# A change to a kernel

A Trainium2 kernel in raw Bass. Each change is traced through the code before it is run; then its result is given, and at the end why.

## The inputs

From the reference program:

~~~python
D_MODEL = 1024
BATCH = 1
SEQ = 1024
DEPTH = 2
GRID_W = 64
CTX_LEN = 256
N_EVEN = (DEPTH + 1) // 2
N_ODD = DEPTH // 2
NORM_EPS = 1e-6
CONV_WIDTH = D_MODEL // 2
CONV_TAPS = 3
RWKV_HEAD = 64
RWKV_HEADS = (D_MODEL // 2) // RWKV_HEAD
RWKV_WIDTH = RWKV_HEADS * RWKV_HEAD
DECAY_LORA = 64
ICLR_LORA = 64
RWKV_GN_EPS = 64e-5
A_COLS = 4 * CONV_WIDTH
RWKV_SHIFT_COLS = 3 * RWKV_WIDTH + DECAY_LORA + ICLR_LORA
RWKV_SPLITS = (RWKV_WIDTH, 2 * RWKV_WIDTH, 3 * RWKV_WIDTH, 3 * RWKV_WIDTH + DECAY_LORA)
EV_PROJ = A_COLS + RWKV_SHIFT_COLS + RWKV_WIDTH
EV_MIX = CONV_WIDTH + RWKV_WIDTH
MLA_HEADS = 8
QK_NOPE = 128
QK_ROPE = 64
V_HEAD = 128
Q_LORA = 384
KV_LORA = 256
MLA_WIDTH = MLA_HEADS * V_HEAD
Z_OFF = Q_LORA + KV_LORA + QK_ROPE
OD_PROJ = Z_OFF + MLA_WIDTH
SM_SCALE = (QK_NOPE + QK_ROPE) ** -0.5
ROPE_THETA = 10000.0
ROPE_PAIRS = QK_ROPE // 4
Q_BLOCK = 128
_first_inputs = first_inputs
_narrow_inputs = first_inputs
DEPTH_2 = 1
MIX_WIDTH = D_MODEL
def setup_inputs(seed=0):
    out = dict(first_inputs(seed))
    for name, value in second_inputs(seed + 1).items():
        if name != "x":
            out[name + "_2"] = value
    return out
def setup_inputs(seed=0):
    import zlib
    import numpy as np
    out = dict(_drawn_inputs(seed))
    spreads = {}
    factors = {}
    for name, (base, spread) in spreads.items():
        noise = np.random.default_rng([zlib.crc32(name.encode()), seed]).standard_normal(out[name].shape)
        drawn = base * np.exp(spread * noise) if base else spread * noise
        out[name] = jnp.asarray(drawn.astype(out[name].dtype))
    for name, factor in factors.items():
        out[name] = (out[name] * factor).astype(out[name].dtype)
    return out
~~~

## The kernel

This version passes the check below. Parts that the changes do not touch are left out, as marked.

~~~python
from contextlib import ExitStack
import concourse.bass as bass
from concourse import mybir
import numpy as np
F32 = mybir.dt.float32
F32R = mybir.dt.float32r
ALU = mybir.AluOpType
ACT = mybir.ActivationFunctionType
AX = mybir.AxisListType.X
P = 128
BANK = 512
D = 1024
# ... lines 13 to 19 left out
CH = 64
# ... lines 21 to 34 left out
    at, plan = 0, {}
# ... lines 36 to 56 left out
    ring.tiles = tiles
# ... lines 58 to 76 left out
    at, n = COL[name]
# ... lines 78 to 105 left out
def phase_start(g, x, ring, late):
    nc = g.nc
    NP, NW = FIRST_PAIRS, 5
# ... lines 109 to 112 left out
    done, rowed, turned, placed, biased = (g.sem(f"ada_{x}") for x in ("done", "rows_copied", "turned", "placed", "biased"))
    squares, sums, logs, rs_ready, normed = (g.sem(f"start_{x}") for x in ("squares", "sums", "logs", "rs", "normed"))
    scb, sc, prod = late.scb, late.sc, late.prod
    with ExitStack() as ctx:
# ... lines 117 to 121 left out
        acc = ctx.enter_context(nc.psum_tensor("ada_ps", [2, NP * P], F32))
        back = ctx.enter_context(nc.psum_tensor("ada_back", [P, BANK], F32))
        ps = ctx.enter_context(nc.psum_tensor("start_ps", [P, 3, BANK], F32))
        late_acc = ctx.enter_context(nc.psum_tensor("late_ps", [2, BANK], F32))
# ... lines 126 to 130 left out
        with nc.Block() as block:
# ... lines 132 to 231 left out
            def _(dve):
# ... lines 233 to 239 left out
                def norm(i):
                    o, n = GROUPS[i]
                    dve.wait_ge(rs_ready, i + 1)
                    for k in range(0, KD, 4):
                        xk = x[:, k:k + 4, o:o + n]
                        nc.vector.tensor_tensor(xk, xk, rs[:, o:o + n].unsqueeze(1).broadcast_to([P, 4, n]), ALU.mult).then_inc(normed, 1)
# ... lines 246 to 271 left out
def phase_even_inputs(g, h, x_rows, ring, late):
# ... lines 273 to 277 left out
    at = {(KIND[n], nth[n]): n for n in range(N)}
# ... lines 279 to 281 left out
    tables, done = (g.sem(f"ev_{x}") for x in ("tables", "done"))
    full, high, low = (g.sem(f"ev_{x}") for x in ("full_rows", "high_rows", "low_rows"))
    rowed, turned, placed, biased = (g.sem(f"late_{x}") for x in ("rows_copied", "turned", "placed", "biased"))
    ready, scaled, shift_in, both, mixed, tanh = (g.sem(f"ev_{x}") for x in ("ready", "scaled", "shift_in", "both", "mixed", "tanh"))
# ... lines 286 to 297 left out
    with ExitStack() as ctx:
        def sb(name, shape, dt=F32):
            return ctx.enter_context(nc.sbuf_tensor(f"ev_{name}", shape, dt))
# ... lines 301 to 307 left out
        ps = ctx.enter_context(nc.psum_tensor("ev_ps", [P, 2, NG, BANK], F32))
        aux = [ctx.enter_context(nc.psum_tensor(f"ev_aux{x}", [P, BANK], F32)) for x in range(2)]
# ... lines 310 to 312 left out
        with nc.Block() as block:
# ... lines 314 to 352 left out
            def _(pe):
# ... lines 354 to 384 left out
                def late_tiles(first, last):
                    for j in range(first, last):
# ... lines 387 to 670 left out
                    clamp(p, 2)
                    dve.wait_ge(rs, p + 1)
                    stt(out=kk[:], in0=mk[:], scalar=kk1024[:, p:p + 1], in1=L[:], op0=ALU.mult, op1=ALU.mult).then_inc(kk_done, 1)
                    decay(p, 0)
                    directed(p, 0)
                    shift("v", p)
                    decay(p, 1)
                    n = at["gc", p]
                    dve.wait_ge(u_out, NG * (p + 1))
                    for b, (o, m) in enumerate(GROUPS):
                        q = seg_of[b][1]
                        dve.wait_ge(done, NG * n + b + 1)
                        tt(pad[:, q:q + m], ps[:, n % 2, b, 0:m], res[:, o:o + m], ALU.mult).then_inc(cu, 1)
                    dve.wait_ge(cu, NG * (p + 1))
                    wc = [col(g, "conv_w", 4 * tap + p) for tap in range(3)]
                    ts(tmp[:], pad[:, 0:W_], wc[0], None, ALU.mult).then_inc(y, 1)
                    for tap in (1, 2):
                        dve.wait_ge(y, 3 * p + tap)
                        stt(out=tmp[:], in0=pad[:, tap:tap + W_], scalar=wc[tap], in1=tmp[:], op0=ALU.mult, op1=ALU.add).then_inc(y, 1)
                    directed(p, 1)
                    tt(t1[:], kd[:, 0], kd[:, 1], ALU.add).then_inc(ksum, 1)
                    dve.wait_ge(ksum, p + 1)
                    stt(out=t1[:], in0=t1[:], scalar=col(g, "r_k", p), in1=mr[:], op0=ALU.mult, op1=ALU.mult).then_inc(rksum, 1)
                    n = at["gb", p]
                    dve.wait_ge(y, 3 * p + 3)
                    for b, (o, m) in enumerate(GROUPS):
                        q = seg_of[b][1]
                        dve.wait_ge(done, NG * n + b + 1)
                        tt(res[:, o:o + m], ps[:, n % 2, b, 0:m], tmp[:, q - 1:q - 1 + m], ALU.mult).then_inc(byb, 1)
                    dve.wait_ge(z_out, NG * (p + 1))
                    dve.wait_ge(byb, NG * (p + 1))
                    tt(res[:], res[:], tmp[:, 0:T], ALU.mult).then_inc(gated, 1)
                    for c, (o, m) in enumerate(CH3):
                        dve.wait_ge(bon_mm, 3 * p + c + 1)
                        tt(t1[:, o:o + m], aux[c % 2][:, 0:m], mv[:, o:o + m], ALU.mult).then_inc(bon_out, 1)
        close_ring(g, ring)
        g.live += [*late.loaded, late.even, late.odd]
LEVELS = (2, 4, 8, 16)
@phase
def phase_scan(g):
    nc = g.nc
    NL = len(LEVELS)
    NB = T // P
# ... lines 714 to 721 stand in the diff
    yst = {(d, b): g.sem(f"sc_stored{d}{b}") for d in range(2) for b in range(2)}
    levels_ready = g.sem("sc_level_masks")
    consts, zeroed = g.sem("sc_consts"), g.sem("sc_zeroed")
    def done(eng, x, d, n, r=None):
        k = reps.get(x, 1)
        eng.wait_ge(S[x, d], n * k + (k if r is None else r + 1))
    def first_token(d, n):
        if d == 0:
            return P * n
        return P * (NBC - 1 - n) if n < NBC else CTX + P * (NB - 1 - n)
    HEADS = [(p, h) for h in range(2) for p in range(4)]
    ORDER = [(0, 1), (1, 0)]
    half = lambda x: slice(64 * x, 64 * x + 64)
    with ExitStack() as ctx:
        def sb(name, shape):
            return ctx.enter_context(nc.sbuf_tensor(f"sc_{name}", shape, F32))
        ar, bk, vt = sb("ar", [P, 3, 2, 4, 2, P]), sb("bk", [P, 2, 2, 4, 2, P]), sb("vt", [P, 2, 2, 4, P])
        mB, mK = sb("mB", [P, 2, 2, 8, 2, CH]), sb("mK", [P, 2, 2, 8, 2, CH])
# ... lines 740 to 751 stand in the diff
                def load(n):
                    for d in range(2):
                        at = first_token(d, n)
                        if n >= 3:
                            done(sp, "YS", d, n - 3)
                        sp.dma_start(ar[:, n % 3, d].rearrange("c p k t -> c (p k) t"),
                                     g.arT[d].rearrange("c p k t -> c (p k) t")[:, :, at:at + P]).then_inc(ld[d, n % 2], 16)
                        if n >= 2:
                            done(sp, "trBK", d, n - 2)
                        sp.dma_start(bk[:, n % 2, d].rearrange("c p k t -> c (p k) t"),
                                     g.bkT[d].rearrange("c p k t -> c (p k) t")[:, :, at:at + P]).then_inc(ld[d, n % 2], 16)
                        sp.dma_start(vt[:, n % 2, d], g.vT[:, :, at:at + P]).then_inc(ld[d, n % 2], 16)
                def store(n):
                    for d in range(2):
                        at = first_token(d, n)
                        done(sp, "y", d, n)
                        sp.dma_start(g.yT[d][:, :, at:at + P], y[:, n % 2, d]).then_inc(yst[d, n % 2], 16)
                load(0)
                for dst, src in ((m1, "m1"), (mx, "mx"), (lm, "lm"), (hm, "hm"), (am, "am"), (eye, "eye32")):
                    sp.dma_start(dst[:], g.ins[src]).then_inc(consts, 16)
                load(1)
                for n in range(NB + 1):
                    if n >= 1:
                        store(n - 1)
                    if n + 2 < NB:
                        load(n + 2)
                for d in range(2):
                    for b in range(2):
                        sp.wait_ge(yst[d, b], 16 * (NB // 2))
            @block.tensor
            def _(pe):
                mm = nc.tensor.matmul
                def settle():
                    pe.nop(nofuse=True)
                def gram(n, x):
                    for d in range(2):
                        if x == 0:
                            pe.wait_ge(ld[d, n % 2], 48 * (n // 2 + 1))
                            if n:
                                done(pe, "Pev", d, n - 1)
                                done(pe, "zf", d, n - 1)
                        else:
                            done(pe, "mB", d, n)
                        settle()
                        for p in range(4):
                            for q in range(2):
                                for h in range(2):
                                    r, c = half(h), half(q)
                                    last = mm((bA, bB)[h][d][c, 128 * p:128 * p + 128], bk[r, n % 2, d, p, x, c], ar[r, n % 3, d, p, :, c],
                                              start=True, stop=True)
                        last.then_inc(S[("gB", "gK")[x], d], 2)
                def turn_v(n):
                    for d in range(2):
                        done(pe, "mK", d, n, 0)
                        for p in range(4):
                            last = nc.tensor.transpose(bA[d][:, 128 * p:128 * p + 128], vt[:, n % 2, d, p], g.ident[:])
                        last.then_inc(S["trV", d], 1)
                def turn_bk(n, x):
                    for d in range(2):
                        if x == 0:
                            done(pe, "mK", d, n, 1)
                        else:
                            done(pe, "Vev", d, n)
                        for p in range(4):
                            last = nc.tensor.transpose((bB, bA)[x][d][:, 128 * p:128 * p + 128], bk[:, n % 2, d, p, x], g.ident[:])
                        last.then_inc(S["trBK", d], 1)
                def mask_v(n):
                    for d in range(2):
                        done(pe, "Vev", d, n)
                        done(pe, "BKev", d, n, 0)
                        settle()
                        for j, (p, h) in enumerate(HEADS):
                            for q in range(2):
                                c = half(q)
                                last = mm(bB[d][c, 64 * j:64 * j + 64], mK[c, n % 2, d, j, 0],
                                          V[c, n % 2, d, 128 * p + 64 * h:128 * p + 64 * h + 64], start=True, stop=True)
                        last.then_inc(S["MV", d], 1)
                def level_p(n, l):
                    for d in range(2):
# ... lines 831 to 853 stand in the diff
                        done(pe, "X", d, n, NL)
                        settle()
                        a, o = (0, 1) if d == 0 else (1, 0)
                        for j in range(8):
                            for q in range(2):
                                ra, ro = 64 * q + 32 * a, 64 * q + 32 * o
                                last = mm(bA[d][ro:ro + 32, 32 * j:32 * j + 32], mB[ra:ra + 32, n % 2, d, j, 0, 32 * o:32 * o + 32],
                                          X[ra:ra + 32, d, j], start=True, stop=True, tile_position=(ra, ro))
                        last.then_inc(S["lastP", d], 1)
                def last_z(n):
                    for d in range(2):
                        done(pe, "Pev", d, n)
                        settle()
                        a, o = (0, 1) if d == 0 else (1, 0)
                        for j in range(8):
                            for q in range(2):
                                ra, ro = 64 * q + 32 * a, 64 * q + 32 * o
                                last = mm(bB[d][ra:ra + 32, 32 * j:32 * j + 32], P5[ro:ro + 32, d, j], Z[ro:ro + 32, d, j],
                                          start=True, stop=True, tile_position=(ro, ra))
                        last.then_inc(S["lastZ", d], 1)
                def state_w(n, e):
                    if n or e:
                        m, f = (n, 0) if e else (n - 1, 1)
                        for d in range(2):
                            done(pe, "snew", d, m, f)
                            done(pe, "y1", d, m, f)
                            done(pe, "y", d, m, f)
                    else:
                        pe.wait_ge(zeroed, 1)
                    settle()
                    for p in range(4):
                        for h in range(2):
                            for d in range(2):
                                o, c = 256 * h + 64 * p, half(ORDER[d][e])
                                last = mm((bC, bD)[h][d][c, o:o + 64], ar[half(h), n % 3, d, p, 0, c], St[half(h), d, p], start=True, stop=True)
                                if p == 3 and h == 1:
                                    last.then_inc(S["W", d], 1)
                def state_u(n, e):
                    for d in range(2):
                        done(pe, "Wev", d, n, 2 * e + 1)
                        if e == 0:
                            done(pe, "zf", d, n)
                    settle()
                    for j in range(8):
                        for d in range(2):
                            o, c = slice(64 * j, 64 * j + 64), half(ORDER[d][e])
                            last = mm(bC[d][c, o], Zf[c, n % 2, d, j], W[c, d, o], start=True, stop=True)
                            if j == 7:
                                last.then_inc(S["U", d], 1)
                def state_ys(n, e):
                    b = n % 2
                    for d in range(2):
                        done(pe, "Uev", d, n, e)
                    settle()
                    for p in range(4):
                        for x in (2, 3, 0, 1):
                            for h in range(2):
                                for d in range(2):
                                    c, r, j = half(ORDER[d][e]), half(h), 4 * h + p
                                    o, ov = half(j), half(2 * p + h)
                                    at = 64 * p + (256 if x >= 2 else 0)
                                    lhs, rhs = ((U[c, d, o], mB[c, b, d, j, 1]), (V[c, b, d, ov], mK[c, b, d, j, 1]),
                                                (Bt[c, b, d, 0, ov], U[c, d, o]), (Bt[c, b, d, 1, ov], V[c, b, d, ov]))[x]
                                    mm(bD[d][r, at:at + 64], lhs, rhs, start=x % 2 == 0, stop=x % 2 == 1)
                    for p in range(4):
                        for h in range(2):
                            for d in range(2):
                                c, r = half(ORDER[d][e]), half(h)
                                last = mm(bC[d][r, 64 * p:64 * p + 64], St[r, d, p], ar[r, n % 3, d, p, 1, c], start=True, stop=True)
                                if p == 3 and h == 1:
                                    last.then_inc(S["YS", d], 1)
                pe.wait_ge(consts, 96)
                for n in range(NB + 1):
                    new, old = n < NB, n >= 1
                    if new:
                        gram(n, 0)
                    if old:
                        state_w(n - 1, 0)
                    if new:
                        gram(n, 1)
                    if old:
                        state_u(n - 1, 0)
                    if new:
                        turn_v(n)
                        turn_bk(n, 0)
# ... lines 939 to 946 stand in the diff
                    if new:
                        level_z(n, 0)
                        level_p(n, 1)
                    if old:
                        state_u(n - 1, 1)
                    if new:
                        level_z(n, 1)
                        level_p(n, 2)
                    if old:
                        state_ys(n - 1, 1)
                    if new:
                        level_z(n, 2)
                        level_p(n, 3)
                        level_z(n, 3)
                        last_p(n)
                        last_z(n)
            @block.gpsimd
            def _(pool):
                pool.wait_ge(consts, 96)
                for n in range(NB):
                    for d in range(2):
                        done(pool, "mB", d, n)
                        if n:
                            done(pool, "P", d, n - 1, NL - 1)
                        nc.gpsimd.tensor_tensor(mD[:, d], mB[:, n % 2, d, :, 0], hm[:].unsqueeze(1).broadcast_to([P, 8, CH]),
                                                ALU.mult).then_inc(S["blocks", d], 1)
            @block.vector
            def _(dve):
                tt, stt = nc.vector.tensor_tensor, nc.vector.scalar_tensor_tensor
                flat = lambda t: t.rearrange("s j c -> s (j c)")
                def masked(n, x, h):
                    for d in range(2):
                        done(dve, ("gB", "gK")[x], d, n, h)
                        tt((mB, mK)[x][:, n % 2, d, 4 * h:4 * h + 4].rearrange("s j k t -> s j (k t)"),
                           (bA, bB)[h][d][:].rearrange("s (j c) -> s j c", j=4),
                           m1[:, d].rearrange("s k t -> s (k t)").unsqueeze(1).broadcast_to([P, 4, 2 * CH]),
                           ALU.mult).then_inc(S[("mB", "mK")[x], d], 1)
                def base(n):
                    for d in range(2):
                        done(dve, "diag", d, n)
                        tt(Z[:, d], dg[:, d], mx[:, d, 1].unsqueeze(1).broadcast_to([P, 8, 32]), ALU.mult).then_inc(S["z0", d], 1)
                    for d in range(2):
                        done(dve, "z0", d, n)
                        tt(Z[:, d], Z[:, d], eye[:].unsqueeze(1).broadcast_to([P, 8, 32]), ALU.add).then_inc(S["Zbase", d], 1)
                    for d in range(2):
                        done(dve, "Zbase", d, n)
                        nc.vector.transpose(flat(X[:, d]), flat(Z[:, d])).then_inc(S["X", d], 1)
                def level_mask(n, l):
# ... lines 995 to 1007 stand in the diff
                    for d in range(2):
                        tt(Zf[:, n % 2, d].rearrange("s j (a c) -> s j a c", a=2), Z[:, d].unsqueeze(2).broadcast_to([P, 8, 2, 32]),
                           hm[:].rearrange("s (a c) -> s a c", a=2).unsqueeze(1).broadcast_to([P, 8, 2, 32]), ALU.mult).then_inc(S["zdiag", d], 1)
                def inverse_corner(n):
                    for d in range(2):
                        o = 32 * (1 - d)
                        done(dve, "zdiag", d, n)
                        done(dve, "lastZ", d, n)
                        z = Zf[:, n % 2, d, :, o:o + 32]
                        stt(out=z, in0=bB[d][:, 0:256].rearrange("s (j c) -> s j c", j=8), scalar=am[:, d:d + 1], in1=z,
                            op0=ALU.mult, op1=ALU.add).then_inc(S["zf", d], 1)
                def state_w(n, e):
                    for d in range(2):
                        c = half(ORDER[d][e])
                        done(dve, "W", d, n, e)
                        if e == 0:
                            done(dve, "MVev", d, n)
                        for h in range(2):
                            o = slice(256 * h, 256 * h + 256)
                            tt(W[c, d, o], (bC, bD)[h][d][c, o], MV[c, n % 2, d, o], ALU.add).then_inc(S["Wev", d], 1)
                def state_s(n, e):
                    for d in range(2):
                        done(dve, "YS", d, n, e)
                        tt(tmp[:, d].rearrange("c p i -> c (p i)"), St[:, d].rearrange("c p i -> c (p i)"),
                           bD[d][:, 256:512], ALU.add).then_inc(S["stmp", d], 1)
                    for d in range(2):
                        pc = g.PC[:, d, first_token(d, n) // CH + ORDER[d][e]]
                        done(dve, "stmp", d, n, e)
                        tt(St[:, d], tmp[:, d], pc.unsqueeze(2).broadcast_to([P, 4, CH]), ALU.mult).then_inc(S["snew", d], 1)
                def output(n, e):
                    for d in range(2):
                        yq = y[:, n % 2, d, :, half(ORDER[d][e])]
                        done(dve, "y1", d, n, e)
                        tt(yq, bD[d][:, 0:256].rearrange("c (p t) -> c p t", p=4), yq, ALU.add).then_inc(S["y", d], 1)
                nc.vector.memset(St[:], 0.0).then_inc(zeroed, 1)
                dve.wait_ge(consts, 96)
                for d in range(2):
                    tt(lmh[:, d].rearrange("s l (a c) -> s l a c", a=2), lm[:, d].unsqueeze(2).broadcast_to([P, NL, 2, 32]),
                       hm[:].rearrange("s (a c) -> s a c", a=2).unsqueeze(1).broadcast_to([P, NL, 2, 32]), ALU.mult).then_inc(levels_ready, 1)
                dve.wait_ge(levels_ready, 2)
                for n in range(NB + 1):
                    new, old = n < NB, n >= 1
                    if new:
                        masked(n, 0, 0)
                        masked(n, 0, 1)
                    if old:
                        state_w(n - 1, 0)
                    if new:
# ... lines 1056 to 1058 left out
                    if old:
                        state_s(n - 1, 0)
                        output(n - 1, 0)
                    if new:
                        level_mask(n, 0)
                    if old:
                        state_w(n - 1, 1)
                    if new:
                        level_add(n, 0)
                        level_mask(n, 1)
                        level_add(n, 1)
                        level_mask(n, 2)
                    if old:
                        state_s(n - 1, 1)
                    if new:
                        level_add(n, 2)
                    if old:
                        output(n - 1, 1)
                    if new:
                        level_mask(n, 3)
                        level_add(n, 3)
                        inverse_diagonal(n)
                        inverse_corner(n)
            @block.scalar
            def _(act):
                cp = lambda o, i: nc.scalar.activation(o, i, ACT.Copy)
                def diagonal(n):
                    for d in range(2):
                        done(act, "mB", d, n)
                        if n:
                            done(act, "z0", d, n - 1)
                        for c in range(4):
                            k, a = slice(32 * c, 32 * c + 32), 32 * (c % 2)
                            cp(dg[k, d], mB[k, n % 2, d, :, 0, a:a + 32]).then_inc(S["diag", d], 1)
                def turned_v(n):
                    for d in range(2):
                        done(act, "trV", d, n)
                        cp(V[:, n % 2, d], bA[d][:]).then_inc(S["Vev", d], 1)
                def turned_bk(n, x):
                    for d in range(2):
                        done(act, "trBK", d, n, x)
                        cp(Bt[:, n % 2, d, x], (bB, bA)[x][d][:]).then_inc(S["BKev", d], 1)
                def masked_v(n):
# ... lines 1102 to 1107 stand in the diff
                        cp(P5[:, d].rearrange("s j c -> s (j c)"), bA[d][:, 0:256]).then_inc(S["Pev", d], 1)
                def state_u(n, e):
                    for d in range(2):
                        c = half(ORDER[d][e])
                        done(act, "U", d, n, e)
                        cp(U[c, d], bC[d][c]).then_inc(S["Uev", d], 1)
                def output(n, e):
                    for d in range(2):
                        done(act, "YS", d, n, e)
                        if e == 0 and n >= 2:
                            act.wait_ge(yst[d, n % 2], 16 * (n // 2))
                        cp(y[:, n % 2, d, :, half(ORDER[d][e])], bC[d][:, 0:256].rearrange("c (p t) -> c p t", p=4)).then_inc(S["y1", d], 1)
                for n in range(NB + 1):
                    new, old = n < NB, n >= 1
                    if new:
                        diagonal(n)
                    if old:
                        state_u(n - 1, 0)
                    if new:
                        turned_v(n)
                        turned_bk(n, 0)
# ... lines 1129 to 1140 stand in the diff
    nc = g.nc
    hi, lo = mix
    loaded = [g.sem(f"eg_loaded{p}") for p in range(4)]
    extra = [g.sem(f"eg_extra{p}") for p in range(4)]
    conv_in = [g.sem(f"eg_conv_in{j}") for j in range(2)]
    ysum, mean, cen, sq, var, logs, rs = (g.sem(f"eg_{x}") for x in ("ysum", "mean", "centred", "squares", "var", "logs", "rs"))
    normed, plus, gated = (g.sem(f"eg_{x}") for x in ("normed", "plus", "gated"))
    conv_hi, conv_lo, y_hi, y_lo = (g.sem(f"eg_{x}") for x in ("conv_hi", "conv_lo", "y_hi", "y_lo"))
    with ExitStack() as ctx:
        tin = ctx.enter_context(nc.sbuf_tensor("eg_in", [P, 4, 4, T], F32))
        conv = ctx.enter_context(nc.sbuf_tensor("eg_conv", [P, 2, T], F32))
        sqb = ctx.enter_context(nc.sbuf_tensor("eg_sq", [P, 2, T], F32))
        ps = [ctx.enter_context(nc.psum_tensor(f"eg_ps{j}", [P, 3 * BANK], F32)) for j in range(2)]
        tok = [(o, min(BANK, T - o)) for o in range(0, T, BANK)]
        with nc.Block() as block:
            @block.sync
            def _(sp):
                for p in range(4):
                    sp.dma_start(tin[:, p, 0], g.yT[0, :, p]).then_inc(loaded[p], 16)
                    sp.dma_start(tin[:, p, 1], g.yT[1, :, p]).then_inc(loaded[p], 16)
            @block.gpsimd
            def _(pool):
                for p in range(4):
                    if p >= 2:
                        pool.wait_ge(conv_lo, p - 1)
                    pool.dma_start(conv[:, p % 2], g.mixT[p]).then_inc(conv_in[p % 2], 16)
                    pool.dma_start(tin[:, p, 2], g.bonT[p]).then_inc(extra[p], 16)
                    pool.dma_start(tin[:, p, 3], g.zbT[p]).then_inc(extra[p], 16)
                load_tile(pool, ring, 0)
                low_of_tile(nc, pool, ring, 0)
                load_tile(pool, ring, 1)
            @block.tensor
            def _(pe):
                def mean_of(p):
                    pe.wait_ge(ysum, p + 1)
                    if p:
                        pe.wait_ge(cen, p)
                    for o, w in tok:
                        mm = nc.tensor.matmul(ps[0][:, o:o + w], g.ones64[:], tin[:, p, 0, o:o + w], start=True, stop=True)
                    mm.then_inc(mean, 1)
                def variance_of(p):
                    pe.wait_ge(sq, p + 1)
                    if p:
# ... lines 1184 to 1267 left out
def phase_even_out(g, mix, xs, ssum, gate, scale, ring, a0):
# ... lines 1269 to 1272 left out
    done, added = (g.sem(f"eo_{x}") for x in ("done", "added"))
    xs_hi, xs_lo, squared, summed = (g.sem(f"eo_{x}") for x in ("xs_hi", "xs_lo", "squared", "summed"))
    with ExitStack() as ctx:
        def sb(name, shape, dt=F32):
            return ctx.enter_context(nc.sbuf_tensor(f"eo_{name}", shape, dt))
        x, sq = sb("x", [P, 2, T]), sb("sq", [P, T])
        ps = ctx.enter_context(nc.psum_tensor("eo_ps", [P, 2, NG, BANK], F32))
# ... lines 1280 to 1351 left out
def phase_odd_inputs(g, xs, rs, shift, ql, kl, kr, ring, a0):
# ... lines 1353 to 1364 left out
    done, scaled, biased = (g.sem(f"oi_{x}") for x in ("done", "scaled", "biased"))
    sh_hi, sh_lo, offsets, sums, logs, rs_ready = (g.sem(f"oi_{x}") for x in ("shift_hi", "shift_lo", "offsets", "sums", "logs", "rs"))
# ... lines 1367 to 1371 left out
    with ExitStack() as ctx:
        def sb(name, shape, dt=F32):
            return ctx.enter_context(nc.sbuf_tensor(f"oi_{name}", shape, dt))
# ... lines 1375 to 1377 left out
        ps = ctx.enter_context(nc.psum_tensor("oi_ps", [P, 2, 3, BANK], F32))
        aux = [ctx.enter_context(nc.psum_tensor(f"oi_aux{x}", [P, BANK], F32)) for x in range(2)]
# ... lines 1380 to 1551 left out
def phase_odd_heads(g, ql, kl, kr):
    nc = g.nc
    NP, NR, NO = 3, 4, 6
# ... lines 1555 to 1569 left out
    proj, raws, sqs, sums, logs, rss = (g.sem(f"oh_{x}") for x in ("proj", "raw", "squares", "sums", "logs", "rs"))
    normed, rots, cosd, sind, out_dve, out_act = (g.sem(f"oh_{x}") for x in ("normed", "rotated", "cos", "sin", "out_dve", "out_act"))
    stored = [g.sem(f"oh_stored{j}") for j in range(NO)]
    with ExitStack() as ctx:
        def sb(name, shape, dt=F32):
            return ctx.enter_context(nc.sbuf_tensor(f"oh_{name}", shape, dt))
        W = {x: [sb(f"{x}_hi", shape, F32R), sb(f"{x}_lo", shape, F32R), sb(f"{x}_raw", shape)]
# ... lines 1577 to 1581 left out
        pp = ctx.enter_context(nc.psum_tensor("oh_pp", [P, NP, BANK], F32))
        sp_ = ctx.enter_context(nc.psum_tensor("oh_sp", [P, 2, BANK], F32))
        rp = ctx.enter_context(nc.psum_tensor("oh_rp", [P, 2, BANK], F32))
# ... lines 1585 to 1591 left out
        with nc.Block() as block:
# ... lines 1593 to 1615 left out
            def _(pe):
                def project(u):
# ... lines 1618 to 1620 left out
                    if at >= NP:
                        last = [v for v in range(u) if projected(v)][at - NP]
                        if normal(last):
                            pe.wait_ge(sqs, upto(last + 1, normal))
                        else:
                            pe.wait_ge(out_act, last + 1 - upto(last + 1, normal))
# ... lines 1627 to 1752 left out
def phase_diff_attention(g, mix):
# ... lines 1754 to 1760 left out
    NE, NP, LAST = 3, 3, N + 6
# ... lines 1762 to 1768 left out
    sq_done, sums, logs, roots, normed, mix_hi, mix_lo, y_hi, y_lo = (
        g.sem(f"da_{x}") for x in ("squares", "sums", "logs", "roots", "normed", "mix_hi", "mix_lo", "y_hi", "y_lo"))
    hi, lo = mix
    with ExitStack() as ctx:
        def sb(name, shape, dt=F32):
            return ctx.enter_context(nc.sbuf_tensor(f"da_{name}", shape, dt))
# ... lines 1775 to 1779 left out
        big = ctx.enter_context(nc.psum_tensor("da_big", [P, 2, 2 * BANK], F32))
        small = ctx.enter_context(nc.psum_tensor("da_small", [P, 2, BANK], F32))
        tr = ctx.enter_context(nc.psum_tensor("da_tr", [P, BANK], F32))
        po = ctx.enter_context(nc.psum_tensor("da_o", [P, BANK], F32))
# ... lines 1784 to 1993 left out
def phase_second_out(g, mix, h, ops, ssum, raw, ring, a0):
# ... lines 1995 to 1998 left out
    done, added = (g.sem(f"so_{x}") for x in ("done", "added"))
# ... lines 2000 to 2003 left out
    with ExitStack() as ctx:
        def sb(name, shape, dt=F32):
            return ctx.enter_context(nc.sbuf_tensor(f"so_{name}", shape, dt))
        x, sq = sb("x", [P, 2, LAT]), sb("sq", [P, LAT])
        ps = ctx.enter_context(nc.psum_tensor("so_ps", [P, 2, NG, BANK], F32))
# ... lines 2009 to 2105 left out
def phase_odd_out(g, mix, xs, ssum, ring, a0):
# ... lines 2107 to 2110 left out
    done, added = (g.sem(f"oo_{x}") for x in ("done", "added"))
    xs_hi, xs_lo, squared, summed = (g.sem(f"oo_{x}") for x in ("xs_hi", "xs_lo", "squared", "summed"))
    gate = g.mod[:, 2 * (24 + 16):2 * (24 + 24)].rearrange("p (k s) -> p k s", s=2)[:, :, 0]
    with ExitStack() as ctx:
        def sb(name, shape, dt=F32):
            return ctx.enter_context(nc.sbuf_tensor(f"oo_{name}", shape, dt))
        x, sq = sb("x", [P, 2, LAT]), sb("sq", [P, LAT])
        ps = ctx.enter_context(nc.psum_tensor("oo_ps", [P, 2, NG, BANK], F32))
# ... lines 2119 to 2187 left out
def phase_mixer_inputs(g, xs, rs, ring, a0):
# ... lines 2189 to 2198 left out
    NP, NR, NO = 3, 3, 4
# ... lines 2200 to 2203 left out
    S = {x: g.sem(f"mi_{x}") for x in (
        "v_hi", "v_lo", "tables", "gates_w", "padded", "row_sums", "row_logs", "col_sums", "col_logs", "rs", "rs_col",
        "proj", "evac", "squares", "sums", "logs", "roots", "summand", "rotated", "tables_w", "cos", "sin", "out_dve", "out_act", "weights",
        "e", "u1", "um1", "den", "recden", "lnu", "kahan", "eq", "sp", "w8", "tiny_ready",
        "conv", "ga", "gx", "sig_a", "sig_x", "tanh", "a", "igx", "a2", "m2", "lnm", "mult", "u", "h", "gelu", "gated", "ysq", "ysum",
        "ysums", "ylogs", "yrs", "ynorm")}
# ... lines 2210 to 2218 left out
    with ExitStack() as ctx:
        def sb(name, shape, dt=F32):
            return ctx.enter_context(nc.sbuf_tensor(f"mi_{name}", shape, dt))
# ... lines 2222 to 2229 left out
        pp = ctx.enter_context(nc.psum_tensor("mi_pp", [P, NP, BANK], F32))
        sp_ = ctx.enter_context(nc.psum_tensor("mi_sp", [P, 2, BANK], F32))
        gp = ctx.enter_context(nc.psum_tensor("mi_gp", [P, 2, BANK], F32))
        rp = ctx.enter_context(nc.psum_tensor("mi_rp", [P, BANK], F32))
# ... lines 2234 to 2309 left out
                    nc.tensor.matmul(sp_[:, h % 2], g.ones64[:], sq[:, h % 2], start=True, stop=True).then_inc(S["sums"], 1)
# ... lines 2311 to 2594 left out
def phase_latent_attention(g, mix, ring):
# ... lines 2596 to 2608 left out
    both = (slice(0, 64), slice(64, 128))
    with ExitStack() as ctx:
        def sb(x, shape, dt=F32):
            return ctx.enter_context(nc.sbuf_tensor(f"ma_{x}", shape, dt))
# ... lines 2613 to 2619 left out
        ps = ctx.enter_context(nc.psum_tensor("ma_s", [P, 3 * BANK], F32))
        tr = ctx.enter_context(nc.psum_tensor("ma_tr", [P, 3 * BANK], F32))
        po = ctx.enter_context(nc.psum_tensor("ma_o", [P, 2, BANK], F32))
# ... lines 2623 to 2765 left out
def phase_ffn(g, h, ops, raw, rs, operands):
# ... lines 2767 to 2772 left out
    BANKS = ["Y", "Z", "Y", "X", "Y", "Z", "Y"]
# ... lines 2774 to 2781 left out
    sums, logs, rs_ready, done = (g.sem(f"ff_{x}") for x in ("sums", "logs", "rs", "done"))
# ... lines 2783 to 2788 left out
    steps, last, evac, stored, last_stored = (g.sem(f"ff_{x}") for x in ("steps", "last", "evacuated", "stored", "last_stored"))
    with ExitStack() as ctx:
        def sb(name, shape, dt=F32, side="right"):
            return ctx.enter_context(nc.sbuf_tensor(f"ff_{name}", shape, dt, side=side))
        w_hi, w_lo = sb("w_hi", [P, PROD, HK, P], F32R), sb("w_lo", [P, PROD, HK, P], F32R)
        e = sb("w_sums", [P, HK, BANK])
        ps = ctx.enter_context(nc.psum_tensor("ff_ps", [P, 8, BANK], F32))
# ... lines 2796 to 2803 left out
        bank_of = [{"Y": 0, "Z": 1, "X": 2}, {"Y": 5, "Z": 6, "X": 7}]
        bank = lambda u, name: ps[:, bank_of[u % 2][name]]
# ... lines 2806 to 2852 left out
        with nc.Block() as block:
            @block.sync
            def _(sp):
                for u in range(2, NU):
                    sp.wait_ge(w_lo_done, PROD * (u - 1))
                    for half in range(2):
                        s = 2 * (u % 2) + half
                        sp.dma_start(raw[:, s], g.ins["w_up"][u + NU * half]).then_inc(loaded[s], 16)
                def load_mid(q, j):
# ... lines 2862 to 2867 left out
                    else:
                        t = 2 * j + (NK if q in ("b21", "b22") else 0)
                        half = first if q in ("b11", "b21") else second
                        for p_ in range(2):
                            sp.wait_ge(mid_stored[p_], 16 * (t // 2 + 1))
                        sp.dma_start(pairs[q][j].rearrange("p (a c) -> p a c", a=2), g.mid[t:t + 2, :, half].rearrange("a p c -> p a c")).then_inc(b_in[q][j], 16)
                def down_weights(half, ks, j):
                    part, pair_ = divmod(ks * NP_ + j, FFN_PART // 2)
                    return g.ins["w_down"][part, HK * half:HK * half + HK, :, 2 * pair_:2 * pair_ + 2].rearrange("m p k c -> p m (k c)")
# ... lines 2877 to 2925 left out
            def _(pe):
# ... lines 2927 to 2950 left out
                def down(s):
# ... lines 2952 to 2961 left out
                    for m in range(HK):
                        mm = product(nc, group(i)[:, m], (w_hi[:, w_slot(s), m], w_lo[:, w_slot(s), m]),
                                     (wslot(w_hi, t_slot(s)), wslot(w_lo, t_slot(s))), DFRESH[i] and k == 0, k == NK - 1, not DFRESH[i])
                        if s == NS - 1:
                            mm.then_inc(last, 1)
# ... lines 2967 to 2978 left out
            def _(act):
# ... lines 2980 to 3058 left out
                keep(p5, 0, P5, "Z", c22, p5_kept)
# ... lines 3060 to 3065 left out
                for u in range(1, NU):
# ... lines 3067 to 3074 left out
                    keep(p5, u, P5, "Z", c22, p5_kept)
# ... lines 3076 to 3092 left out
            def _(dve):
                tt, stt = nc.vector.tensor_tensor, nc.vector.scalar_tensor_tensor
                def add(u, j):
                    s = 2 * (u % 2)
                    if u >= 2:
                        for half in range(2):
                            dve.wait_ge(loaded[s + half], 16 * (u // 2))
# ... lines 3100 to 3112 left out
                def corner(u, name, j, kept, mine, x_, half):
# ... lines 3114 to 3119 left out
                    tt(rows[x_][:, half], bank(u, name), {"X": p1, "Y": p5, "Z": u2}[name], ALU.add).then_inc(mine, 1)
# ... lines 3121 to 3202 left out
                for u in range(NU):
# ... lines 3204 to 3224 left out
                    corner(u, "X", P2, p1_kept, c11, 0, first)
# ... lines 3226 to 3238 left out
                    corner(u, "Z", P3, u2_kept, c12, 0, second)
# ... lines 3240 to 3261 left out
                for m in range(HK):
                    dve.wait_ge(last, m + 1)
# ... lines 3264 to 3274 left out
        def sb(name, shape):
            return ctx.enter_context(nc.sbuf_tensor(name, shape, F32))
# ... lines 3277 to 3352 left out
def lay_out(v):
# ... lines 3354 to 3383 left out
    half = np.arange(P) // 64
# ... lines 3385 to 3387 left out
    return {
        "cols": np.ascontiguousarray(table),
        "ident": ident, "ones": np.ones((P, P), f), "ones64": (half[:, None] == half[None, :]).astype(f),
# ... lines 3391 to 3393 left out
        "c_rows": np.ascontiguousarray(np.broadcast_to(np.stack([v["c"].reshape(-1), v["c_ctx"].reshape(-1)]), (P, 2, D))),
# ... lines 3395 to 3412 left out
        "restart": np.broadcast_to((np.arange(T) % CH != 0).astype(f), (P, T)).copy(),
# ... lines 3414 to 3434 left out
    both = lambda m: np.kron(np.eye(2, dtype=f), m)
    return {"perm_axial": both(perm), "cs_axial": np.concatenate([cs, cs]), "perm_rot": both(perm2),
            "cs_rot": np.concatenate([cs2, cs2])}
def scan_masks():
# ... lines 3439 to 3448 left out
        same = r // (2 * b) == c // (2 * b)
        lm[:, 0, i], lm[:, 1, i] = same & (r // b > c // b), same & (r // b < c // b)
    half = (np.arange(P) // 32) % 2
    return {"m1": m1, "mx": mx, "lm": lm, "hm": (half[:, None] == t // 32).astype(f),
            "am": np.stack([half == 0, half == 1], axis=1).astype(f), "eye32": (r == c).astype(f)}
# ... lines 3454 to 3464 left out
~~~

## The check

Each version is built for the chip and then run in the instruction-level simulator with its race detector on. The run must end, and the outputs must be finite and agree with the reference within bounds. A version can fail by a data race, a semaphore race, a deadlock, NaN or inf, wrong values, a read of memory that it has not written, or a refusal by the build. The simulator fills memory that was never written with NaN and refuses most reads of bytes that still belong to an earlier tile. The race detector takes semaphore waits and drains, with what follows from them, as order. Queue order serves between TensorE's matmuls and transposes, except in the row-tile case below; on another engine it does not order a compute instruction's write after an earlier compute instruction's read, whatever the distance. It also counts as data races, when nothing orders them, two engines on one PSUM bank and 32-partition quadrant, reads included; two matmuls from different row tiles of one tiling mode into one bank and quadrant; and two Pool instructions in which different Q7 cores both read or both write the same 16 partitions, the cores being counted from each operand's start partition. A wait on an engine's compute instruction covers its earlier compute instructions. Most reads of SBUF or PSUM bytes last written under another tensor's name are refused, padding included.

## Change 1, to the kernel above

~~~diff
--- before.py
+++ after.py
@@ -714,8 +714,8 @@
     NBC = CTX // P
     names = ["gB", "gK", "trV", "trBK", "MV", "P", "Z", "lastP", "lastZ", "W", "U", "YS",
              "mB", "mK", "z0", "Zbase", "X", "Pm", "Zadd", "zdiag", "zf", "Wev", "stmp", "snew", "y",
-             "diag", "blocks", "Uev", "Vev", "BKev", "MVev", "Pev", "y1"]
-    reps = {"gB": 2, "gK": 2, "mB": 2, "mK": 2, "trBK": 2, "BKev": 2, "P": NL, "Z": NL, "Pm": NL, "Zadd": NL, "X": NL + 1, "diag": 4,
+             "diag", "blocks", "Uev", "Vev", "BKev", "MVev", "Pev", "y1", "Zs"]
+    reps = {"Zs": 2 * NL, "gB": 2, "gK": 2, "mB": 2, "mK": 2, "trBK": 2, "BKev": 2, "P": NL, "Z": NL, "Pm": NL, "Zadd": NL, "X": NL + 1, "diag": 4,
             "W": 2, "U": 2, "YS": 2, "Wev": 4, "Uev": 2, "stmp": 2, "snew": 2, "y1": 2, "y": 2}
     S = {(x, d): g.sem(f"sc_{x}{d}") for x in names for d in range(2)}
     ld = {(d, b): g.sem(f"sc_loaded{d}{b}") for d in range(2) for b in range(2)}
@@ -740,12 +740,17 @@
         V, Bt, MV, Zf = sb("V", [P, 2, 2, BANK]), sb("Bt", [P, 2, 2, 2, BANK]), sb("MV", [P, 2, 2, BANK]), sb("Zf", [P, 2, 2, 8, CH])
         dg, Z, X, P5 = (sb(x, [P, 2, 8, 32]) for x in ("diag", "Z", "X", "P5"))
         mD, Pm = sb("mD", [P, 2, 8, CH]), sb("Pm", [P, 2, 8, CH])
+        Zs = sb("Z_swapped", [P, 2, 4, 32])
         W, U = sb("W", [P, 2, BANK]), sb("U", [P, 2, BANK])
         St, tmp, y = sb("S", [P, 2, 4, CH]), sb("Stmp", [P, 2, 4, CH]), sb("y", [P, 2, 2, 4, P])
         m1, mx = sb("m1", [P, 2, 2, CH]), sb("mx", [P, 2, 2, 32])
         lmh = sb("lm_halves", [P, 2, NL, CH])
         lm, hm, am, eye = sb("lm", [P, 2, NL, 32]), sb("hm", [P, CH]), sb("am", [P, 2]), sb("eye", [P, 32])
-        bA, bB, bC, bD = ([ctx.enter_context(nc.psum_tensor(f"sc_b{x}{d}", [P, BANK], F32)) for d in range(2)] for x in "ABCD")
+        bAB = [ctx.enter_context(nc.psum_tensor(f"sc_bAB{d}", [P, 2 * BANK], F32)) for d in range(2)]
+        bA, bB = ([b[:, BANK * x:BANK * x + BANK] for b in bAB] for x in range(2))
+        bC, bD = ([ctx.enter_context(nc.psum_tensor(f"sc_b{x}{d}", [P, BANK], F32)) for d in range(2)] for x in "CD")
+        CROSSED = [(j, q, crossed) for jj in range(4) for q in range(2) for j, crossed in ((jj, False), (jj + 4, True))]
+        level_out = lambda d: bAB[d][:].rearrange("s (j c) -> s j c", j=8)[:, :, 0:32]
         with nc.Block() as block:
             @block.sync
             def _(sp):
@@ -831,23 +836,22 @@
                         done(pe, "X", d, n, l)
                         if l == 0:
                             done(pe, "BKev", d, n, 1)
+                            done(pe, "MVev", d, n)
                             done(pe, "blocks", d, n)
                         settle()
-                        for j in range(8):
-                            for q in range(2):
-                                c = half(q)
-                                last = mm(bA[d][c, 32 * j:32 * j + 32], mD[c, d, j], X[c, d, j], start=True, stop=True)
+                        for j, q, crossed in CROSSED:
+                            c, o = half(q), half(1 - q if crossed else q)
+                            last = mm(bAB[d][o, 128 * j:128 * j + 32], mD[c, d, j], X[c, d, j], start=True, stop=True)
                         last.then_inc(S["P", d], 1)
                 def level_z(n, l):
                     for d in range(2):
                         done(pe, "Pm", d, n, l)
-                        if l == 0:
-                            done(pe, "MVev", d, n)
+                        done(pe, "Zs", d, n, 2 * l + 1)
                         settle()
-                        for j in range(8):
-                            for q in range(2):
-                                c = half(q)
-                                last = mm(bB[d][c, 32 * j:32 * j + 32], Pm[c, d, j], Z[c, d, j], start=True, stop=True)
+                        for j, q, crossed in CROSSED:
+                            o, c = half(q), half(1 - q if crossed else q)
+                            last = mm(bAB[d][o, 128 * j:128 * j + 32], Pm[c, d, j], Zs[c, d, j - 4] if crossed else Z[c, d, j],
+                                      start=True, stop=True)
                         last.then_inc(S["Z", d], 1)
                 def last_p(n):
                     for d in range(2):
@@ -939,8 +943,8 @@
                     if old:
                         state_ys(n - 1, 0)
                     if new:
+                        mask_v(n)
                         turn_bk(n, 1)
-                        mask_v(n)
                         level_p(n, 0)
                     if old:
                         state_w(n - 1, 1)
@@ -995,13 +999,13 @@
                     for d in range(2):
                         done(dve, "P", d, n, l)
                         tt(Pm[:, d].rearrange("s j (a c) -> s j a c", a=2),
-                           bA[d][:, 0:256].rearrange("s (j c) -> s j c", j=8).unsqueeze(2).broadcast_to([P, 8, 2, 32]),
+                           level_out(d).unsqueeze(2).broadcast_to([P, 8, 2, 32]),
                            lmh[:, d, l].rearrange("s (a c) -> s a c", a=2).unsqueeze(1).broadcast_to([P, 8, 2, 32]),
                            ALU.mult).then_inc(S["Pm", d], 1)
                 def level_add(n, l):
                     for d in range(2):
                         done(dve, "Z", d, n, l)
-                        tt(flat(Z[:, d]), flat(Z[:, d]), bB[d][:, 0:256], ALU.add).then_inc(S["Zadd", d], 1)
+                        tt(Z[:, d], Z[:, d], level_out(d), ALU.add).then_inc(S["Zadd", d], 1)
                         done(dve, "Zadd", d, n, l)
                         nc.vector.transpose(flat(X[:, d]), flat(Z[:, d])).then_inc(S["X", d], 1)
                 def inverse_diagonal(n):
@@ -1102,6 +1106,14 @@
                     for d in range(2):
                         done(act, "MV", d, n)
                         cp(MV[:, n % 2, d], bB[d][:]).then_inc(S["MVev", d], 1)
+                def swapped(n, l):
+                    for d in range(2):
+                        if l == 0:
+                            done(act, "Zbase", d, n)
+                        else:
+                            done(act, "Zadd", d, n, l - 1)
+                        for q in range(2):
+                            cp(Zs[half(1 - q), d], Z[half(q), d, 4:8]).then_inc(S["Zs", d], 1)
                 def corner(n):
                     for d in range(2):
                         done(act, "lastP", d, n)
@@ -1129,12 +1141,18 @@
                     if old:
                         output(n - 1, 0)
                     if new:
+                        masked_v(n)
                         turned_bk(n, 1)
-                        masked_v(n)
+                        swapped(n, 0)
+                        swapped(n, 1)
                     if old:
                         state_u(n - 1, 1)
+                    if new:
+                        swapped(n, 2)
+                    if old:
                         output(n - 1, 1)
                     if new:
+                        swapped(n, 3)
                         corner(n)
 @phase
 def phase_even_gate(g, mix, ring):
~~~

### Trace

1. Hunks in order.
- Semaphore "Zs" is added with `reps` 2·NL = 8.
- New SBUF `Zs` [P,2,4,32]. `bA`/`bB` become banks 0 and 1 of the two-bank `bAB[d]`. `CROSSED` and `level_out` are new.
- `level_p` gains the MVev wait at l == 0 and writes `bAB[d][o, 128j:128j+32]`. `level_z` loses the MVev wait, gains a Zs wait, writes the same columns and reads `Zs`.
- PE order: `mask_v` now precedes `turn_bk(n, 1)`.
- DVE `level_mask` and `level_add` read `level_out(d)`.
- ACT gains `swapped`; `masked_v` now precedes `turned_bk(n, 1)`; four `swapped` calls are placed.

2. Space and legality. PSUM stays 2·2 + 4 = 8 banks. `Zs` costs 1 KiB per partition; the total cannot be formed. Each matmul output is 32 columns at 128j, inside one bank: j 0..3 in bank A, j 4..7 in bank B. The existing `state_w` copies show nothing about crossed partitions, but the crossed matmul is a legal tile: the row comes from the operands' start partition and the column from the output's, each 0 or 64. Both SBUF operands start at `c`. The ACT copy moves 64 partitions between starts 0 and 64; whether the builder accepts that, the Trainium skill does not say.

3. Values. `level_out` views 1024 columns as j=8, c=128, first 32: exactly the written columns. In `level_p`, j ≥ 4 from rows half(q) lands in half(1−q). `level_mask` makes `Pm[half(1−q), j]`, masked by `lmh`, whose `hm` depends on `(arange(P)//32) % 2` and whose `lm` is built from r and c of the shape of `eye32`, so it repeats across the halves as far as printed. In `level_z` crossed, c = half(1−q): `Pm[c, j]` holds chunk q's product, `Zs[half(1−q), j−4]` = `Z[half(q), j]`, and the output returns to half(q). The layout agrees with `Z[:, d]` in `level_add`.

4. Row tiles within one group. `level_p`, jj fixed: q=0 gives (rows 0, bank A, partitions 0–63) and (rows 0, bank B, 64–127); q=1 gives (rows 64, A, 64–127) and (rows 64, B, 0–63). Each bank × quadrant has one row tile. `level_z`: A 0–63 from rows 0, A 64–127 from rows 64, B 0–63 from rows 64 (q=0 crossed), B 64–127 from rows 0. The mapping is the same as in `level_p`, so no conflict arises inside or between them.

5. Zs counts. `swapped` adds 2 per level per d: after (n, l) the count is 8n + 2l + 2. `done(pe,"Zs",d,n,2l+1)` waits 8n + 2l + 2: n=0 gives 2, 4, 6, 8; n=1, l=0 gives 10. One engine increments it, so the wait is exact.

6. Overwrite of `Zs`. `swapped(n,l)` waits Zadd(n,l−1), which follows `done(dve,"Z",d,n,l−1)`, so `level_z(n,l−1)` has finished reading. `swapped(n,0)` waits Zbase(n). The call of `base(n)` is in left-out lines 1056–1058, between `state_w(n−1,0)` and `state_s`, so after `level_add(n−1,3)`, which waited for Z(n−1,3). Ordered.

7. ACT read of `Z` against DVE writes. `level_add(n,l)` waits Z(n,l), whose PE group waited Zs(n,l). `base(n+1)` follows `level_add(n,3)`. The concurrent DVE transpose only reads `Z`. Closed by the Zs wait.

8. Bank A before `level_p(n,0)`. `turn_bk(n,1)` writes bA after Vev; ACT copies it; `done(pe,"BKev",d,n,1)` waits 2n+2. Bank B: `mask_v` waits BKev(n,0), ACT's `masked_v` reads it, and the moved `done(pe,"MVev",d,n)` guards `level_p`. Both ACT readers are done first.

9. Banks between levels. `level_z(n,l)` waits Pm(n,l), the DVE read of both banks. `level_p(n,l+1)` waits X at 5n + l + 2, the transpose issued after `done(dve,"Zadd")`, so the add's read of both banks is complete. `last_p` waits X(n,4), likewise after `level_add(n,3)`; `last_z` waits Pev, which follows lastP. The 32×32 tiles there are thus semaphore-ordered after the level matmuls. `inverse_corner` reads bB after lastZ, which follows ACT's `corner` read of bA for that d. `gram(n+1,0)` still waits Pev and zf. Can DVE and ACT meet in one bank? DVE's first level read follows P(n,0), which follows MVev and BKev; ACT's next PSUM read of bA/bB is `corner`, after lastP. No overlap.

10. Row tiles across groups. `mask_v` writes bB half(q) from rows half(q); `level_p` writes it from the other rows, but MVev orders them through MV. `gram`'s writes are ordered through mB/mK as before.

11. Unwritten PSUM. The DVE reads only columns written in that level, all 128 partitions, under the single name `sc_bAB{d}`. `Zs` is written in full by both q copies before the wait passes.

12. Deadlock, middle trip. ACT: `output(n−1,0)`, `masked_v(n)`, `turned_bk(n,1)`, `swapped(n,0)`, `swapped(n,1)`, `state_u(n−1,1)`, `swapped(n,2)`, `output(n−1,1)`, `swapped(n,3)`, `corner(n)`.
- `masked_v` needs `mask_v`, which needs Vev and BKev(n,0), earlier on ACT.
- `swapped(n,0)` needs Zbase(n), which needs diag(n), first on ACT; DVE's earlier `state_w(n−1,0)` needs MVev(n−1) only.
- `swapped(n,1)` needs Zadd(n,0). DVE before it: `output(n−1,0)` (y1, earlier on ACT), `level_mask(n,0)`, `state_w(n−1,1)` (PE W, needing snew, y1, y of e=0), then Z(n,0), needing Pm(n,0) and Zs(n,0). None needs Uev(n−1,1).
- `state_u(n−1,1)` needs PE U. PE before it: `level_p(n,1)` needs X(n,1), from `level_add(n,0)`; Wev is earlier on DVE.
- PE `level_z(n,1)` needs Zs(n,1), already issued, and Pm(n,1). `swapped(n,2)` needs Zadd(n,1), whose DVE predecessor is `level_mask(n,1)`. Reachable.
- `output(n−1,1)` needs YS; PE passes `level_p(n,2)` (X(n,2)) and `state_ys(n−1,1)` (Uev, issued).
- `swapped(n,3)` needs Zadd(n,2): DVE `state_s(n−1,1)` needs YS, then Z(n,2) needs Zs(n,2) and Pm(n,2). DVE `output(n−1,1)` needs y1, issued before `swapped(n,3)`.
- Per-d order: every engine runs d=0 then d=1 within each loop over d, and no d=0 wait needs a later d=1 step of its own engine.
The trips n=0 and n=NB drop the old or new steps and only remove waits. No cycle.

13. Same-engine neighbours. The two copies in `swapped` write disjoint halves of `Zs`; successive levels are ordered through Zadd. `level_mask` rewriting `Pm` follows `level_add`'s wait on Z, as does the `X` transpose after P via Pm and Z.

14. Weighing. No race, cycle or layout error was found. The residual risks are a builder objection to the cross-half ACT copy or to the crossed 64×64 tile, and the unseen mask construction. The riskiest new access is `level_p(n,0)` writing bank B while ACT copies MV out; `done(pe, "MVev", d, n)` closes it. The forecast is a pass.

Verdict before the run: it passes the check (chance of passing: 82 in 100).

### Result

The version passed the check. It also gave the right result on a Trainium2 chip.

## Why change 1 passed

A near version failed with a data race:

~~~text
PsumBankConflict: PSUM bank conflict (core 0): PE WRITE(sc_bA0) and the earlier PE WRITE(sc_bA0) both use PSUM bank 0, partitions 64-95, and nothing orders them: the earlier instruction is PE instruction #2810 and engine PE is only synchronized with PE instructions through #2772. PSUM collision: two Tensor Engine matmuls from different row tiles (stationary operands at SBUF partitions 64 and 0, tiling mode 64x64) write the same PSUM bank quadrant (partitions 64-127 and 64-127) without ordering. The PE array runs different row tiles of one tiling mode concurrently; on trn2 this is NRT error 1004 (PSUM_COLLISION) at 4 or more fp32 columns per matmul and silently wrong sums at 1-2 columns.
[cut]
~~~

From that version to this one (the hunks that bear on the fault; 5 others are left out):

~~~diff
--- before.py
+++ after.py
@@ -747,5 +747,9 @@
         lmh = sb("lm_halves", [P, 2, NL, CH])
         lm, hm, am, eye = sb("lm", [P, 2, NL, 32]), sb("hm", [P, CH]), sb("am", [P, 2]), sb("eye", [P, 32])
-        bA, bB, bC, bD = ([ctx.enter_context(nc.psum_tensor(f"sc_b{x}{d}", [P, BANK], F32)) for d in range(2)] for x in "ABCD")
+        bAB = [ctx.enter_context(nc.psum_tensor(f"sc_bAB{d}", [P, 2 * BANK], F32)) for d in range(2)]
+        bA, bB = ([b[:, BANK * x:BANK * x + BANK] for b in bAB] for x in range(2))
+        bC, bD = ([ctx.enter_context(nc.psum_tensor(f"sc_b{x}{d}", [P, BANK], F32)) for d in range(2)] for x in "CD")
+        CROSSED = [(j, q, crossed) for jj in range(4) for q in range(2) for j, crossed in ((jj, False), (jj + 4, True))]
+        level_out = lambda d: bAB[d][:].rearrange("s (j c) -> s j c", j=8)[:, :, 0:32]
         with nc.Block() as block:
             @block.sync
@@ -833,10 +837,10 @@
                         if l == 0:
                             done(pe, "BKev", d, n, 1)
+                            done(pe, "MVev", d, n)
                             done(pe, "blocks", d, n)
                         settle()
-                        for j in range(8):
-                            for q in range(2):
-                                c, o = half(q), half(1 - q if j % 2 else q)
-                                last = mm(bA[d][o, 32 * j:32 * j + 32], mD[c, d, j], X[c, d, j], start=True, stop=True)
+                        for j, q, crossed in CROSSED:
+                            c, o = half(q), half(1 - q if crossed else q)
+                            last = mm(bAB[d][o, 128 * j:128 * j + 32], mD[c, d, j], X[c, d, j], start=True, stop=True)
                         last.then_inc(S["P", d], 1)
                 def level_z(n, l):
@@ -844,12 +848,9 @@
                         done(pe, "Pm", d, n, l)
                         done(pe, "Zs", d, n, 2 * l + 1)
-                        if l == 0:
-                            done(pe, "MVev", d, n)
                         settle()
-                        for j in range(8):
-                            for q in range(2):
-                                o, c = half(q), half(1 - q if j % 2 else q)
-                                last = mm(bB[d][o, 32 * j:32 * j + 32], Pm[c, d, j], Zs[c, d, j // 2] if j % 2 else Z[c, d, j],
-                                          start=True, stop=True)
+                        for j, q, crossed in CROSSED:
+                            o, c = half(q), half(1 - q if crossed else q)
+                            last = mm(bAB[d][o, 128 * j:128 * j + 32], Pm[c, d, j], Zs[c, d, j - 4] if crossed else Z[c, d, j],
+                                      start=True, stop=True)
                         last.then_inc(S["Z", d], 1)
                 def last_p(n):
~~~

The exposed place is the crossed matmuls in `level_p` and `level_z`, where stationary operands starting at partition 0 and at partition 64 both write into PSUM.

The deciding rule is stated by the message and by the Trainium skill's page "PSUM — Partial Sum Buffer": matmuls from different row tiles of one tiling mode must not write one bank and quadrant unordered, and queue order does not order them.

The near version wrote `bA[d][o, 32 * j:32 * j + 32]` with `o = half(1 - q if j % 2 else q)`. There j=0, q=1 (rows 64) and j=1, q=0 (rows 0) both land in partitions 64–127 of `sc_bA0`. This matches the message's tiles and partitions; it gives only #2810 and #2772, so this pair is likely, not named. Its `level_z` has the same pattern on `bB` (not reported). The original kernel was safe because rows and output shared `c`.

Here `bAB[d][o, 128 * j:128 * j + 32]` puts j 0..3 (uncrossed) in columns 0–415, bank 0, and j 4..7 (crossed) in columns 512–927, bank 1. Each bank and quadrant sees one row tile. Because `level_p` now also writes bank 1, the moved `done(pe, "MVev", d, n)` orders it after `mask_v` and its copy.

The trace in hindsight. At least two remarks are false, and neither of these touches the verdict. Step 2 says that `state_w` shows nothing about crossed partitions, but its TensorE matmuls already take operands at `half(h)` and write partitions `half(ORDER[d][e])`, so the crossed 64x64 tile was in the passing kernel. Step 12 says that DVE's `state_w(n−1,0)` needs MVev only, but it also waits on `done(dve, "W", d, n, e)`. Step 4 decided it, listing one row tile for each bank and half in `level_p` and `level_z`; steps 8 and 10 closed the second risk with the MVev wait. The counts 8n + 2l + 2, 2n + 2 and 5n + l + 2 recount correctly.

Step 6 rested on left-out lines for the place of `base(n)`, and step 3 on the unseen construction of `lm`. The result settles the open doubts: the build accepted the cross-half copy and the crossed 64x64 tile, and the values agreed with the reference, on the chip as well.

To carry over. When a change sends tiled matmuls to output partitions other than their operand rows, list for every PSUM bank and quadrant which row tiles of one tiling mode write it, and require either a single row tile or a wait or an explicit drain between them. Recheck the waits on earlier users of any bank the group newly writes.
